# Final RMSNorm and output stores reworked into two token halves, the first half's norm overlapped with the last MLP unit

A Trainium2 kernel in raw Bass, reviewed for correctness before it was run.

## The reference

~~~python
import math
import jax, jax.numpy as jnp
from jax import lax
import numpy as np
D_MODEL = 1024
BATCH = 1
SEQ = 512
DEPTH = 2
DEC_BATCH = 8
DEC_SEQ = 4
PAST_LEN = 256
PAGE_SIZE = 128
N_A = DEPTH // 2
N_B = DEPTH - N_A
MEM_TOKENS = 256
MEM_HEADS = 4
MEM_HEAD_DIM = D_MODEL // 16
MEM_WIDTH = MEM_HEADS * MEM_HEAD_DIM
MIX_WIDTH = D_MODEL - MEM_WIDTH
POOL_WINDOWS = (2, 4, 8, 16)
POOL_GROUPS = len(POOL_WINDOWS)
GROUP_WIDTH = MIX_WIDTH // POOL_GROUPS
POOL_HIST = max(POOL_WINDOWS) - 1
DIFF_HEAD_DIM = 64
DIFF_HEADS = MIX_WIDTH // (2 * DIFF_HEAD_DIM)
DIFF_V_DIM = 2 * DIFF_HEAD_DIM
D_FF = 4 * D_MODEL
ROPE_THETA = 10000.0
Q_BLOCK = 128
RMS_EPS = 1e-6
NEG_INF = -1e30
kernel_name = "yoco_pool_diffattn_mem_decoder_step"
def rmsnorm(x, g):
    xf = x.astype(jnp.float32)
    y = xf * lax.rsqrt(jnp.mean(xf * xf, axis=-1, keepdims=True) + RMS_EPS)
    return (y * g.astype(jnp.float32)).astype(x.dtype)
def rope(x, pos):
    d = x.shape[-1]
    inv = 1.0 / (ROPE_THETA ** (jnp.arange(0, d, 2, dtype=jnp.float32) / d))
    ang = pos.astype(jnp.float32)[:, None] * inv[None, :]
    shape = (1, pos.shape[0]) + (1,) * (x.ndim - 3) + (d,)
    cos = jnp.concatenate([jnp.cos(ang), jnp.cos(ang)], axis=-1).reshape(shape)
    sin = jnp.concatenate([jnp.sin(ang), jnp.sin(ang)], axis=-1).reshape(shape)
    xf = x.astype(jnp.float32)
    rot = jnp.concatenate([-xf[..., d // 2:], xf[..., :d // 2]], axis=-1)
    return (xf * cos + rot * sin).astype(x.dtype)
def multi_scale_pool(u, pos):
    L = u.shape[1]
    c = jnp.cumsum(u.astype(jnp.float32), axis=1)
    outs = []
    for g, w in enumerate(POOL_WINDOWS):
        cg = c[:, :, g]
        prev = jnp.pad(cg, ((0, 0), (w, 0), (0, 0)))[:, :L]
        cnt = jnp.minimum(w, pos + 1).astype(jnp.float32)
        outs.append((cg - prev) / cnt[None, :, None])
    mean = jnp.stack(outs, axis=2)
    return (mean - u.astype(jnp.float32)).astype(u.dtype)
def diff_core(q, k, v, q_pos, k_pos, lam):
    s = jnp.einsum('bqhjd,bkhjd->bhjqk', q, k, preferred_element_type=jnp.float32) * (DIFF_HEAD_DIM ** -0.5)
    mask = k_pos[None, :] <= q_pos[:, None]
    s = jnp.where(mask[None, None, None], s, NEG_INF)
    p = jax.nn.softmax(s, axis=-1)
    a = p[:, :, 0] - lam * p[:, :, 1]
    return jnp.einsum('bhqk,bkhe->bqhe', a.astype(v.dtype), v)
def memory_attention(q, mk, mv):
    s = jnp.einsum('bqhd,bmhd->bhqm', q, mk, preferred_element_type=jnp.float32) * (MEM_HEAD_DIM ** -0.5)
    p = jax.nn.softmax(s, axis=-1)
    return jnp.einsum('bhqm,bmhd->bqhd', p.astype(mv.dtype), mv)
def trunk(x, pos, pool_hist, mem_k, mem_v, past_k, past_v, p):
    B, T, _ = x.shape
    pool_new = []
    k_new = v_new = k_all = v_all = None
    for l in range(DEPTH):
        if l == N_A:
            hk = rmsnorm(x, p['kv_norm'])
            k_new = rope((hk @ p['w_k']).reshape(B, T, DIFF_HEADS, 2, DIFF_HEAD_DIM), pos)
            v_new = (hk @ p['w_v']).reshape(B, T, DIFF_HEADS, DIFF_V_DIM)
            if past_k is None:
                k_all, v_all = k_new, v_new
            else:
                k_all = jnp.concatenate([past_k, k_new], axis=1)
                v_all = jnp.concatenate([past_v, v_new], axis=1)
        h = rmsnorm(x, p['norm1'][l])
        z = h @ p['w_in'][l]
        z_mix, z_mem = z[..., :MIX_WIDTH], z[..., MIX_WIDTH:]
        if l < N_A:
            u = z_mix.reshape(B, T, POOL_GROUPS, GROUP_WIDTH)
            if pool_hist is None:
                ext, pos_ext = u, pos
            else:
                hist = pool_hist[l].reshape(B, POOL_HIST, POOL_GROUPS, GROUP_WIDTH)
                ext = jnp.concatenate([hist, u], axis=1)
                pos_ext = jnp.concatenate([pos[0] - POOL_HIST + jnp.arange(POOL_HIST, dtype=pos.dtype), pos])
            pooled = multi_scale_pool(ext, pos_ext)[:, -T:]
            pool_new.append(ext[:, -POOL_HIST:].reshape(B, POOL_HIST, MIX_WIDTH))
            mix = jnp.einsum('btgc,gcd->btgd', pooled, p['w_pool'][l]).reshape(B, T, MIX_WIDTH) * p['pool_scale'][l]
        else:
            j = l - N_A
            lam_init = 0.8 - 0.6 * math.exp(-0.3 * l)
            lam = (jnp.exp(jnp.sum(p['lambda_q1'][j].astype(jnp.float32) * p['lambda_k1'][j].astype(jnp.float32)))
                   - jnp.exp(jnp.sum(p['lambda_q2'][j].astype(jnp.float32) * p['lambda_k2'][j].astype(jnp.float32)))
                   + lam_init)
            q = rope(z_mix.reshape(B, T, DIFF_HEADS, 2, DIFF_HEAD_DIM), pos)
            k_pos = jnp.arange(k_all.shape[1])
            if past_k is None and T % Q_BLOCK == 0 and T >= Q_BLOCK:
                nblk = T // Q_BLOCK
                qb = q.reshape(B, nblk, Q_BLOCK, DIFF_HEADS, 2, DIFF_HEAD_DIM).transpose(1, 0, 2, 3, 4, 5)
                pb = pos.reshape(nblk, Q_BLOCK)
                ob = lax.map(lambda a: diff_core(a[0], k_all, v_all, a[1], k_pos, lam), (qb, pb))
                o = ob.transpose(1, 0, 2, 3, 4).reshape(B, T, DIFF_HEADS, DIFF_V_DIM)
            else:
                o = diff_core(q, k_all, v_all, pos, k_pos, lam)
            o = rmsnorm(o, p['subln'][j]) * (1.0 - lam_init)
            mix = o.reshape(B, T, MIX_WIDTH)
        mem_out = memory_attention(z_mem.reshape(B, T, MEM_HEADS, MEM_HEAD_DIM), mem_k[l], mem_v[l]).reshape(B, T, MEM_WIDTH)
        x = x + jnp.concatenate([mix, mem_out], axis=-1) @ p['w_out'][l]
        h2 = rmsnorm(x, p['norm2'][l])
        x = x + jnp.square(jax.nn.relu(h2 @ p['w_mlp1'][l])) @ p['w_mlp2'][l]
    y = rmsnorm(x, p['final_norm'])
    return y, jnp.stack(pool_new, axis=0), k_new, v_new
def setup_inputs(seed: int = 0) -> dict:
    key = jax.random.key(seed)
    ks = jax.random.split(key, 32)
    f32 = jnp.float32
    n_pages = PAST_LEN // PAGE_SIZE
    n_used = DEC_BATCH * n_pages
    n_pool = n_used + n_used // 4
    page_table = jax.random.permutation(ks[0], n_pool)[:n_used].reshape(DEC_BATCH, n_pages).astype(jnp.int32)
    nrm = lambda k, s, sc: jax.random.normal(k, s, f32) * sc
    return {
        'x_prompt': nrm(ks[1], (BATCH, SEQ, D_MODEL), 1.0),
        'x_sample': nrm(ks[2], (DEC_BATCH, DEC_SEQ, D_MODEL), 1.0),
        'state_pool': nrm(ks[3], (N_A, DEC_BATCH, POOL_HIST, MIX_WIDTH), 1.0),
        'cache_mem_k': nrm(ks[4], (DEPTH, DEC_BATCH, MEM_TOKENS, MEM_HEADS, MEM_HEAD_DIM), 1.0),
        'cache_mem_v': nrm(ks[5], (DEPTH, DEC_BATCH, MEM_TOKENS, MEM_HEADS, MEM_HEAD_DIM), 1.0),
        'cache_k': nrm(ks[6], (n_pool, PAGE_SIZE, DIFF_HEADS, 2, DIFF_HEAD_DIM), 1.0),
        'cache_v': nrm(ks[7], (n_pool, PAGE_SIZE, DIFF_HEADS, DIFF_V_DIM), 1.0),
        'page_table': page_table,
        'mem_prompt': nrm(ks[8], (BATCH, MEM_TOKENS, D_MODEL), 1.0),
        'norm1': 1.0 + nrm(ks[9], (DEPTH, D_MODEL), 0.05),
        'norm2': 1.0 + nrm(ks[10], (DEPTH, D_MODEL), 0.05),
        'final_norm': 1.0 + nrm(ks[11], (D_MODEL,), 0.05),
        'kv_norm': 1.0 + nrm(ks[12], (D_MODEL,), 0.05),
        'mem_norm': 1.0 + nrm(ks[13], (D_MODEL,), 0.05),
        'w_in': nrm(ks[14], (DEPTH, D_MODEL, D_MODEL), D_MODEL ** -0.5),
        'w_out': nrm(ks[15], (DEPTH, D_MODEL, D_MODEL), D_MODEL ** -0.5),
        'w_mem_k': nrm(ks[16], (DEPTH, D_MODEL, MEM_WIDTH), D_MODEL ** -0.5),
        'w_mem_v': nrm(ks[17], (DEPTH, D_MODEL, MEM_WIDTH), D_MODEL ** -0.5),
        'w_pool': nrm(ks[18], (N_A, POOL_GROUPS, GROUP_WIDTH, GROUP_WIDTH), GROUP_WIDTH ** -0.5),
        'pool_scale': 1.0 + nrm(ks[19], (N_A, MIX_WIDTH), 0.1),
        'w_k': nrm(ks[20], (D_MODEL, MIX_WIDTH), D_MODEL ** -0.5),
        'w_v': nrm(ks[21], (D_MODEL, MIX_WIDTH), D_MODEL ** -0.5),
        'lambda_q1': nrm(ks[22], (N_B, DIFF_HEAD_DIM), 0.1),
        'lambda_k1': nrm(ks[23], (N_B, DIFF_HEAD_DIM), 0.1),
        'lambda_q2': nrm(ks[24], (N_B, DIFF_HEAD_DIM), 0.1),
        'lambda_k2': nrm(ks[25], (N_B, DIFF_HEAD_DIM), 0.1),
        'subln': 1.0 + nrm(ks[26], (N_B, DIFF_V_DIM), 0.05),
        'w_mlp1': nrm(ks[27], (DEPTH, D_MODEL, D_FF), D_MODEL ** -0.5),
        'w_mlp2': nrm(ks[28], (DEPTH, D_FF, D_MODEL), D_FF ** -0.5),
    }
def reference(x_prompt, x_sample, state_pool, cache_mem_k, cache_mem_v, cache_k, cache_v, page_table, mem_prompt,
              norm1, norm2, final_norm, kv_norm, mem_norm, w_in, w_out, w_mem_k, w_mem_v, w_pool, pool_scale,
              w_k, w_v, lambda_q1, lambda_k1, lambda_q2, lambda_k2, subln, w_mlp1, w_mlp2):
    p = dict(norm1=norm1, norm2=norm2, final_norm=final_norm, kv_norm=kv_norm, w_in=w_in, w_out=w_out,
             w_pool=w_pool, pool_scale=pool_scale, w_k=w_k, w_v=w_v, lambda_q1=lambda_q1, lambda_k1=lambda_k1,
             lambda_q2=lambda_q2, lambda_k2=lambda_k2, subln=subln, w_mlp1=w_mlp1, w_mlp2=w_mlp2)
    Bp, Tp, _ = x_prompt.shape
    Bs, Ts, _ = x_sample.shape
    hm = rmsnorm(mem_prompt, mem_norm)
    mem_k_prompt = jnp.einsum('bmd,lde->lbme', hm, w_mem_k).reshape(DEPTH, Bp, MEM_TOKENS, MEM_HEADS, MEM_HEAD_DIM)
    mem_v_prompt = jnp.einsum('bmd,lde->lbme', hm, w_mem_v).reshape(DEPTH, Bp, MEM_TOKENS, MEM_HEADS, MEM_HEAD_DIM)
    pos_p = jnp.arange(Tp, dtype=jnp.int32)
    y_prompt, pool_prompt, k_prompt, v_prompt = trunk(x_prompt, pos_p, None, mem_k_prompt, mem_v_prompt, None, None, p)
    n_pages = page_table.shape[1]
    past_k = cache_k[page_table].reshape(Bs, n_pages * PAGE_SIZE, DIFF_HEADS, 2, DIFF_HEAD_DIM)
    past_v = cache_v[page_table].reshape(Bs, n_pages * PAGE_SIZE, DIFF_HEADS, DIFF_V_DIM)
    pos_s = PAST_LEN + jnp.arange(Ts, dtype=jnp.int32)
    y_sample, pool_sample, k_sample, v_sample = trunk(x_sample, pos_s, state_pool, cache_mem_k, cache_mem_v, past_k, past_v, p)
    return (y_prompt, y_sample, pool_prompt, mem_k_prompt, mem_v_prompt, k_prompt, v_prompt, pool_sample, k_sample, v_sample)
_drawn_inputs = setup_inputs
def setup_inputs(seed=0):
    import zlib
    import numpy as np
    out = dict(_drawn_inputs(seed))
    spreads = {}
    factors = {'lambda_q1': 18.28,
     'lambda_k1': 64.0,
     'lambda_q2': 64.0,
     'lambda_k2': 64.0,
     'subln': 3.684}
    for name, (base, spread) in spreads.items():
        noise = np.random.default_rng([zlib.crc32(name.encode()), seed]).standard_normal(out[name].shape)
        drawn = base * np.exp(spread * noise) if base else spread * noise
        out[name] = __import__('jax').numpy.asarray(drawn.astype(out[name].dtype))
    for name, factor in factors.items():
        out[name] = (out[name] * factor).astype(out[name].dtype)
    return out
~~~

## The kernel before

This version passed the check below.

Parts that the change does not touch are left out, as marked.

~~~python
import concourse.bass as bass
from concourse import mybir
from contextlib import ExitStack
import math
import numpy as np
D = 1024
P = 128
KT = D // P
PROMPT, REQS, STEPS = 512, 8, 4
SAMPLE = REQS * STEPS
TOK = PROMPT + SAMPLE
HALF = TOK // 2
SLOTS = 3
SHIFT = 14.0
PAST, PAGE = 256, 128
PAGES = PAST // PAGE
MEM, MEM_PAIRS, HD = 256, 2, 64
MIXT = 6
HIST = 15
WINDOWS = (2, 4, 8, 16)
EXT = 16 + PROMPT + REQS * (HIST + STEPS)
HEADS = 6
QT = PROMPT // P
SCALE = 64 ** -0.5
EPS = 1e-6
NEG = -1e30
CLAMP, BIG, BIG_END = 1.6e18, 2.0 ** -68, 2.0 ** -8
SUB = 2.0 ** -8
LAM_INIT = 0.8 - 0.6 * math.exp(-0.3)
U_MEM, U_IN0, U_POOL, U_OUT0, U_MLP0 = 0, 8, 16, 22, 30
U_IN1, U_K, U_V, U_OUT1, U_MLP1 = 94, 102, 108, 114, 122
N_UNITS = 186
POOL_COLS = 3 * P
BLOCKS = 4
RAW, HL, PS, TS = 4, 2, 2, 4
IN_ORDER = [[6, 7, 4, 5, 3, 1, 2, 0],
            [6, 7, 0, 1, 2, 3, 4, 5]]
POOL_TILES = IN_ORDER[0][2:]
POOL_OUT = [3, 4, 5, 0, 1, 2]
R_MEM, R_IN0, R_MLP0, R_IN1, R_MLP1, R_FINAL = range(6)
G_MEM, G_IN0, G_MLP0, G_IN1, G_KV, G_MLP1, G_FINAL = range(7)
C_GAIN = 0
C_PSCALE = C_GAIN + 7 * KT
C_SUBLN = C_PSCALE + MIXT
C_LAM = C_SUBLN + 1
C_PARAM = C_LAM + 256
GROUP = 40
K_IDENT = 0
K_CAUSAL = K_IDENT + P
K_DMASK = K_CAUSAL + P
K_SEL = K_DMASK + 4 * SAMPLE
K_ROWJ = K_SEL + 2 * GROUP
K_INVW = K_ROWJ + 2
K_TAB = K_INVW + MIXT
K_CONST = K_TAB + MIXT * 16
DECODE_AT = (8, 12, 17, 23)
def attention_items(layer):
    items = [("mem", pr, i) for pr in range(MEM_PAIRS) for i in range(QT)]
    items.insert(1, ("memdec", 0, 0))
    items.insert(5, ("memdec", 1, 0))
    if layer == 1:
        heads = [("diff", h, i) for h in range(HEADS) for i in range(QT)]
        for c in range(REQS // 2):
            heads.insert(DECODE_AT[c], ("decode", c, 0))
        items += heads
    return items
ITEMS = attention_items(0) + attention_items(1)
L0_ITEMS = len(attention_items(0))
EARLY_HEADS = 4
EARLY = QT * EARLY_HEADS
Y_POOL = 3
FIRST_HEAD = 2 * L0_ITEMS
def build(nc, xT, memT, hist, params, consts, ropes, weights, memK, memV, cacheK, cacheV, pages,
          o_y, o_pool, o_memk, o_memv, o_k, o_v, o_pools, o_vs):
    F32, F32R, I32 = mybir.dt.float32, mybir.dt.float32r, mybir.dt.int32
    ALU, ACT, AX = mybir.AluOpType, mybir.ActivationFunctionType, mybir.AxisListType
    ctx = ExitStack()
    with ctx:
        base = nc.sbuf_base
        slab_bytes = 212800
        ctx.enter_context(nc.sbuf_tensor("slab", [P, slab_bytes // 4], F32))
        top = [(base + 31) // 32 * 32]
        end = base + slab_bytes
# ... lines 84 to 88 left out
        def place(name, shape, dt, at):
            return nc.alloc_sbuf_tensor_at(name, shape, dt, offset=at)
        def new(name, shape, dt=F32):
            return place(name, shape, dt, take(4 * math.prod(shape[1:])))
        X = new("residual", [P, KT, TOK])
        a_at, b_at = take(8 * KT * TOK), take(8 * KT * TOK)
        A = place("operand_a", [P, 2, KT, TOK], F32R, a_at)
        B = place("operand_b", [P, 2, KT, TOK], F32R, b_at)
        Z = new("projected", [P, KT, TOK])
        raw = new("weights_raw", [P, RAW, D])
        split = new("weights_split", [P, HL, 2, D], F32R)
        T = new("staging", [P, TS, TOK])
        sq_at = take(12 * TOK)
        SQ = place("squares", [P, 2, TOK], F32, sq_at)
# ... lines 103 to 129 left out
        O = place("attention_out", [P, 24, P], F32, b_at)
# ... lines 131 to 135 left out
        PT = [T[:, s, 0:512] for s in range(2)]
        ps = ctx.enter_context(nc.psum_tensor("psum", [P, 8, 512], F32))
        ident = con[:, K_IDENT:K_IDENT + P]
        causal = con[:, K_CAUSAL:K_CAUSAL + P]
        def gain(g, k):
            return par[:, C_GAIN + g * KT + k:C_GAIN + g * KT + k + 1]
        epsc, lam_n, gsub, sgn = tiny[:, 0:1], tiny[:, 1:2], tiny[:, 2:3], tiny[:, 3:4]
# ... lines 143 to 151 left out
        NS = MIXT * SAMPLE
        small = [T[:, 2 + i // 2, (i % 2) * NS:(i % 2) * NS + NS] for i in range(4)]
        def sem(name):
            return ctx.enter_context(nc.semaphore(name))
# ... lines 156 to 178 left out
        weighted, turned, copied = sem("weighted"), sem("turned"), sem("copied")
        mixed, drained = sem("mixed"), sem("drained")
        squared, clamped = sem("squared"), sem("clamped")
        new_mixed, new_added = sem("new_mixed"), sem("new_added")
        decode_mixed, decode_copied = sem("decode_mixed"), sem("decode_copied")
        memdec_mixed, memdec_copied = sem("memdec_mixed"), sem("memdec_copied")
        sub_mean = sem("sub_mean")
        sub_root, sub_rms, sub_mm = sem("sub_root"), sem("sub_rms"), sem("sub_mm")
        sub_sample = sem("sub_sample")
        sub_scaled, sub_turned = sem("sub_scaled"), sem("sub_turned")
        const_ready = sem("const_ready")
        lam_dot, lam_exp = sem("lam_dot"), sem("lam_exp")
        y_ready, y_pool_ready, y_scaled = sem("y_ready"), sem("y_pool_ready"), sem("y_scaled")
        stored = sem("stored")
        hid_sq = sem("hid_sq")
        v_stored, k_stored = sem("v_stored"), sem("k_stored")
        memk_stored, memv_stored = sem("memk_stored"), sem("memv_stored")
        pool_stored, pools_stored = sem("pool_stored"), sem("pools_stored")
        act_order, dve_order, pool_order = sem("act_order"), sem("dve_order"), sem("pool_order")
        lo_of = lambda k: slice(k * P, (k + 1) * P)
        class Order:
            def __init__(self, eng, s):
                self.eng, self.sem, self.n = eng, s, 0
            def step(self, ins):
                self.n += 1
                ins.then_inc(self.sem, 1)
            def settle(self):
                self.eng.wait_ge(self.sem, self.n)
            def chain(self, ins):
                self.step(ins)
                self.settle()
        def halves(ap):
            return ap.rearrange("p (a b) -> p a b", a=2)
        def unit_cols(u):
            return POOL_COLS if isinstance(u, int) and U_POOL <= u < U_OUT0 else D
        def unit_psum(j):
            return ps[:, 2 * (j % PS):2 * (j % PS) + 2, 0:HALF]
        chunks = ([("mem", 0, c) for c in range(4)] + [("mem", 1, c) for c in range(4)]
                  + [("page", 0, b) for b in range(REQS)])
        def chunk_ready(eng, loaded, n):
            done = 16 * (n // 2 + 1) if n < 8 else 16 * 4 + 32 * ((n - 8) // 2 + 1)
            eng.wait_ge(loaded[n % 2], done)
        def chunk_of(n):
            kind, a, _ = ITEMS[n]
            l = int(n >= L0_ITEMS)
            return 4 * l + 2 * a if kind == "memdec" else 8 + 2 * a
# ... lines 225 to 232 left out
        EARLY_DONE = FIRST_HEAD + ITEMS[FIRST_HEAD:].index(("diff", EARLY_HEADS - 1, QT - 1)) + 3
        DEC = [n for n, it in enumerate(ITEMS) if it[0] in ("memdec", "decode")]
        MEMDEC = [n for n, it in enumerate(ITEMS) if it[0] == "memdec"]
        def memdec_rows(n):
            return T[:, n % 2, MEM:2 * MEM]
        DECODE = [n for n, it in enumerate(ITEMS) if it[0] == "decode"]
# ... lines 239 to 242 left out
        def _(sp):
            def load(u, first):
                s = u % RAW
                if not first:
                    sp.wait_ge(weight_lo, u - RAW + 1)
                n = unit_cols(u)
                sp.dma_start(raw[:, s, 0:n], weights[u][:, 0:n]).then_inc(raw_loaded[s], 16)
            def load_units(a, b):
                while a < b and (a % RAW or a < RAW):
# ... lines 252 to 254 left out
                if turns > 1:
                    with sp.Fori(0, turns) as t:
                        for s in range(RAW):
                            u = t * RAW + (a + s)
                            sp.wait_ge(weight_lo, u - RAW + 1)
                            sp.dma_start(raw[:, s, :], weights[u]).then_inc(raw_loaded[s], 16)
                    a += turns * RAW
                while a < b:
                    load(a, False)
                    a += 1
            def load_chunks(n):
                at = DEC.index(n)
                if n == DEC[4]:
                    sp.wait_ge(k_roped, 1)
                    sp.wait_ge(q_roped, 1)
                c0 = chunk_of(n)
                for part, mem_part, pages_part, loaded, used in ((0, memK, cacheK, k_loaded, scored),
                                                                 (1, memV, cacheV, v_loaded, mixed)):
                    if at >= 1:
                        sp.wait_ge(used, DEC[at - 1] + 1)
                    for c in (c0, c0 + 1):
                        s = c % 2
                        kind, l, i = chunks[c]
                        if kind == "mem":
                            sp.dma_start(kv[:, s, part, 0:1024], mem_part[l, i]).then_inc(loaded[s], 16)
                        else:
                            for g in range(PAGES):
                                page = sp.value_load(pg[0:1, PAGES * i + g:PAGES * i + g + 1], min_val=0,
                                                     max_val=cacheK.shape[0] - 1)
                                sp.dma_start(kv[:, s, part, g * 768:(g + 1) * 768], pages_part[page])\
                                    .then_inc(loaded[s], 16)
            sp.dma_start(par[:, :], params).then_inc(par_loaded, 16)
            sp.dma_start(memX[:, 0:KT // 2, :], memT[:, 0:KT // 2, :]).then_inc(memx_loaded, 16)
            load_units(0, 1)
            sp.dma_start(memX[:, KT // 2:KT, :], memT[:, KT // 2:KT, :]).then_inc(memx_loaded_late, 16)
            load_units(1, 2)
            sp.dma_start(X[:, :, :], xT).then_inc(x_loaded, 16)
            load_units(2, 4)
            sp.dma_start(con[:, :], consts).then_inc(con_loaded, 16)
            sp.dma_start(pg[:, :], pages).then_inc(pg_loaded, 16)
            load_units(4, 12)
            sp.dma_start(histb[:, :, :, :], hist).then_inc(hist_loaded, 16)
            sp.wait_ge(norm_lo, KT)
            sp.wait_ge(sq_ready, KT)
            load_chunks(DEC[0])
            load_units(12, 16)
            load_chunks(DEC[1])
            load_units(16, U_OUT0)
            load_chunks(DEC[2])
            load_units(U_OUT0, U_K)
            load_chunks(DEC[3])
            load_units(U_K, U_K + 3)
            sp.wait_ge(mixed, DEC[3] + 1)
            sp.dma_start(rope[:, :, :], ropes).then_inc(rope_loaded, 16)
            load_units(U_K + 3, U_OUT1 + HL)
            sp.wait_ge(pg_loaded, 16)
            for n in DEC[4:]:
                load_chunks(n)
            load_units(U_OUT1 + HL, N_UNITS)
            for k in range(KT):
                if k < KT - Y_POOL:
                    sp.wait_ge(y_ready, k + 1)
                else:
                    sp.wait_ge(y_pool_ready, k - (KT - Y_POOL) + 1)
                sp.dma_start(o_y[:, k, :], Z[:, k, :]).then_inc(stored, 16)
            sp.wait_ge(stored, 16 * KT)
        @block.tensor
        def _(pe):
            def unit(u, j, act, kts=tuple(range(KT)), cols=TOK, ready=None, base_kt=0, first=False, mid=None, late=None):
                pe.wait_ge(weight_lo, u + 1)
                if not first:
                    pe.wait_ge(unit_out, u - PS + 1)
                n = cols // 2 if cols == TOK else cols
                for q, k in enumerate(kts):
                    if ready:
                        ready(k)
                    if mid and q == len(kts) // 2:
                        mid()
                    if late and q == 3 * len(kts) // 4:
                        late()
                    w = lambda r: split[:, j % HL, r, lo_of(k - base_kt)]
                    for wr, ar in ((0, 0), (0, 1), (1, 0)):
                        for hf in range(cols // n):
                            mm = pe.matmul(ps[:, 2 * (j % PS) + hf, 0:n], w(wr), act[:, ar, k, hf * n:(hf + 1) * n],
                                           start=(q == 0 and wr == 0 and ar == 0),
                                           stop=(q == len(kts) - 1 and wr == 1))
                mm.then_inc(unit_done, 1)
            def norm_sum(r, cols=TOK):
                last = r == R_FINAL
                pe.wait_ge(sq_summed, (KT - 1) * (r + 1) - last)
                n = cols // 2 if cols == TOK else cols
                for hf in range(cols // n):
                    mm = pe.matmul(ps[:, 6 + hf, 0:n], ones[:, :], sq_sum[:, hf * n:(hf + 1) * n],
                                   start=True, stop=not last)
                if last:
                    pe.wait_ge(sq_ready, KT * (r + 1))
                    for hf in range(2):
                        mm = pe.matmul(ps[:, 6 + hf, 0:n], ones[:, :], SQ[:, (KT - 1) % 2, hf * n:(hf + 1) * n],
                                       start=False, stop=True)
                mm.then_inc(norm_mm, 1)
            def normed(g):
                return lambda k: pe.wait_ge(norm_lo, KT * g + k + 1)
            def mlp(u0, h2, hidden, g, r, done):
                def block_(i, u, first):
                    for j in range(KT):
                        unit(u + j, u0 + j, h2, ready=normed(g) if first and j == 0 else None)
                        if first and j == 0:
                            norm_sum(r)
                    for j in range(KT):
                        ready = (lambda k: pe.wait_ge(hid_lo, i * KT + (done + k + 1))) if j == 0 else None
                        unit(u + (KT + j), u0 + j, hidden, ready=ready)
                block_(0, u0, True)
                for i in range(1, BLOCKS):
                    block_(i, u0 + 2 * KT * i, False)
            def scores(n):
                kind, a, i = ITEMS[n]
                l = int(n >= L0_ITEMS)
                sc = score_banks(n)
                if n >= FIRST_HEAD + SLOTS:
                    pe.wait_ge(exped, n - SLOTS + 1)
                elif n > FIRST_HEAD:
                    pe.wait_ge(exped, FIRST_HEAD)
                elif n:
                    pe.wait_ge(exped, n)
                if kind == "mem":
                    for hh in range(2):
# ... lines 381 to 534 left out
            for j in range(KT):
# ... lines 536 to 540 left out
                if j == 1:
                    pe.wait_ge(root_ready, 2)
                    for m in range(4):
                        for kt in range(2):
# ... lines 545 to 561 left out
            for j in range(KT):
# ... lines 563 to 566 left out
                if j == 2:
                    scores(L0_ITEMS + 1)
                    pe.wait_ge(root_ready, R_IN1 + 1)
                if j >= 3:
                    memory_step(L0_ITEMS, 2 * (j - 3) + 1)
# ... lines 572 to 574 left out
            for j in range(MIXT + 1):
                if j < MIXT:
                    unit(U_V + j, j, B)
                if j >= 1:
                    h = j - 1
                    if h == MIXT - 1:
                        pe.wait_ge(q_roped, 1)
                        pe.wait_ge(k_roped, 1)
                        pe.wait_ge(v_ready, h)
                        pe.wait_ge(unit_out, U_V + h)
                        scores(FIRST_HEAD)
                        scores(FIRST_HEAD + 1)
                    pe.wait_ge(unit_out, U_V + h + 1)
                    if h == 0:
                        pe.wait_ge(drained, FIRST_HEAD)
# ... lines 590 to 593 left out
                    pe.transpose(ps[0:SAMPLE, 5 + 2 * (h % 2), 0:P], T[:, h % TS, PROMPT:TOK], ident)\
                        .then_inc(v_turned, 1)
            pe.wait_ge(unit_out, U_OUT1)
            pe.wait_ge(v_ready, MIXT)
            attention(FIRST_HEAD, len(ITEMS))
            pe.wait_ge(drained, len(ITEMS))
            def turn_head(h):
                pe.wait_ge(sub_scaled, h + 1)
# ... lines 602 to 606 left out
            pe.wait_ge(squared, QT * HEADS + 1)
            pe.matmul(ps[:, 6, 0:NS], ones[:, :], SQ[:, 0, 0:NS], start=True, stop=True)
            pe.matmul(ps[:, 7, 0:NS], ones[:, :], SQ[:, 1, 0:NS], start=True, stop=True).then_inc(sub_mm, 1)
            for h in range(2, HEADS):
                turn_head(h)
            pe.wait_ge(cat_lo, 2)
            pe.wait_ge(mix_lo, MIXT + 4)
            def head_ready(k):
                if k in (3, 4, 5):
                    pe.wait_ge(mix_lo, MIXT + k + 2)
            for j in range(KT):
                unit(U_OUT1 + j, j, A, kts=(6, 7, 0, 1, 2, 3, 4, 5), ready=head_ready if j == 0 else None)
            mlp(U_MLP1, B, A, G_MLP1, R_MLP1, BLOCKS * KT)
            norm_sum(R_FINAL)
        @block.scalar
        def _(act):
            own = Order(act, act_order)
            def weight_high(u, s, turn_value, first=False):
                act.wait_ge(raw_loaded[s], turn_value)
                if not first:
                    act.wait_ge(unit_done, u - HL + 1)
                n = unit_cols(u)
                act.activation(split[:, s % HL, 0, 0:n], raw[:, s, 0:n], ACT.Copy).then_inc(weight_hi, 1)
            def high(u):
                if u < N_UNITS:
                    weight_high(u, u % RAW, 16 * (u // RAW + 1), u < HL)
            def norm_high(g, k, src, dst):
                act.activation(dst, src, ACT.Copy, scale=gain(g, k)).then_inc(norm_hi, 1)
            def square(r, k, src, cols):
                if k >= 2 or r:
                    act.wait_ge(sq_summed, (KT - 1) * r + (max(k - 2, 1) if k >= 2 else 0))
                act.activation(SQ[:, k % 2, 0:cols], src, ACT.Square).then_inc(sq_ready, 1)
            def root(r, cols=TOK):
                act.wait_ge(norm_mm, r + 1)
                if r == R_MEM:
                    act.activation(rms_mem[:, :], ps[:, 6, 0:MEM], ACT.Sqrt, bias=epsc, scale=1.0 / D)\
                        .then_inc(root_ready, 1)
                else:
                    act.activation(halves(rms[:, :]), ps[:, 6:8, 0:HALF], ACT.Sqrt, bias=epsc, scale=1.0 / D)\
                        .then_inc(root_ready, 1)
            def residual_tile(u, o, r, gs):
                act.wait_ge(unit_out, u + 1)
                for g, dst in gs:
                    norm_high(g, o, X[:, o, :], dst[:, 0, o, :])
                square(r, o, X[:, o, :], TOK)
            def mlp(u0, hidden, r, nr, gs):
                def turn(i, j):
                    return i * 64 + 16 * ((u0 + j + HL) // RAW + 1)
                for j in range(KT):
                    weight_high(u0 + j + HL, (u0 + j + HL) % RAW, turn(0, j))
                    if j == 0:
                        root(r)
                    act.wait_ge(unit_out, u0 + j + 1)
                    act.activation(hidden[:, 0, j, :], T[:, j % TS, :], ACT.Square).then_inc(hid_hi, 1)
                with act.Fori(0, BLOCKS - 1) as i:
                    u = i * (2 * KT) + u0
                    for j in range(KT, 2 * KT):
                        weight_high(u + (j + HL), (u0 + j + HL) % RAW, turn(i, j))
                    for j in range(KT):
                        act.wait_ge(unit_out, u + (2 * KT + j + 1))
                        act.activation(hidden[:, 0, j, :], T[:, j % TS, :], ACT.Square).then_inc(hid_hi, 1)
                        weight_high(u + (2 * KT + j + HL), (u0 + j + HL) % RAW, turn(i, 2 * KT + j))
                u = u0 + (BLOCKS - 1) * 2 * KT
                for j in range(KT):
                    residual_tile(u + KT + j, j, nr, gs)
                    high(u + KT + j + HL)
            def items_exp(n):
                kind, a, i = ITEMS[n]
                l = int(n >= L0_ITEMS)
                act.wait_ge(biased, n + 1)
                if n >= slots(n):
                    act.wait_ge(turned, n - slots(n) + 1)
                s, pr, sc = n % SLOTS, probs(n), score_banks(n)
                n_keys = {"mem": MEM, "memdec": MEM, "diff": (i + 1) * P, "decode": PAST + SAMPLE}[kind]
                for j in range(1 if kind in ("memdec", "decode") else 2):
                    ins = act.activation(pr[:, j, 0:n_keys], sc[:, j, 0:n_keys], ACT.Exp,
# ... lines 683 to 792 left out
            for j, o in enumerate(POOL_OUT):
                act.wait_ge(unit_done, U_POOL + j + 1)
                act.activation(halves(B[:, 0, o, :]), unit_psum(j), ACT.Copy,
                               scale=par[:, C_PSCALE + o:C_PSCALE + o + 1]).then_inc(out_hi, 1)
                high(U_POOL + j + HL)
            for j in range(KT):
# ... lines 799 to 830 left out
            def head_high(h):
                act.wait_ge(sub_turned, h + 1)
                act.activation(A[:, 0, h, 0:PROMPT], ps[:, h, :], ACT.Copy, scale=gsub).then_inc(mix_hi, 1)
            act.wait_ge(sub_mean, 2)
            act.wait_ge(squared, QT * HEADS)
            own.step(act.activation(SQ[:, 0, 0:NS], small[0], ACT.Square))
            act.activation(SQ[:, 1, 0:NS].rearrange("p (h t) -> p h t", h=MIXT), Z[:, 0:MIXT, PROMPT:TOK], ACT.Square,
                           scale=BIG).then_inc(squared, 1)
            act.wait_ge(sub_mean, 3)
            act.activation(rr[:, EARLY:], ss[:, EARLY:], ACT.Sqrt, bias=eps_sub, scale=SUB).then_inc(sub_root, 1)
            act.wait_ge(v_stored, 32)
            head_high(0)
            act.wait_ge(sub_mean, 4)
            act.activation(small[0], small[1], ACT.Sqrt, bias=eps_sub, scale=SUB).then_inc(sub_root, 1)
            for h in range(1, HEADS):
                head_high(h)
            act.wait_ge(sub_sample, 1)
            act.activation(A[:, 0, 0:MIXT, PROMPT:TOK], Z[:, 0:MIXT, PROMPT:TOK], ACT.Copy, scale=gsub)\
               .then_inc(mix_hi, 1)
            for j in range(KT):
                residual_tile(U_OUT1 + j, j, R_MLP1, [(G_MLP1, B)])
                high(U_OUT1 + j + HL)
            mlp(U_MLP1, A, R_MLP1, R_FINAL, [])
            root(R_FINAL)
        @block.vector
        def _(dve):
            own = Order(dve, dve_order)
            def weight_rest(u, s, first=False):
                dve.wait_ge(weight_hi, u + 1)
                n = unit_cols(u)
                dve.tensor_tensor(split[:, s % HL, 1, 0:n], raw[:, s, 0:n], split[:, s % HL, 0, 0:n].bitcast(F32),
                                  ALU.subtract).then_inc(weight_lo, 1)
            def rest(u):
                if u < N_UNITS:
                    weight_rest(u, u % RAW)
            def norm_rest(g, k, src, dst):
# ... lines 867 to 869 left out
            def pair_of(op, k, cols=TOK):
                return op[:, 0, k, 0:cols], op[:, 1, k, 0:cols]
            def inverse(r):
                dve.wait_ge(root_ready, r + 1)
                t = rms_mem[:, :] if r == R_MEM else rms[:, :]
                dve.reciprocal(t, t).then_inc(rms_ready, 1)
            def add_residual(u, j, o):
                dve.wait_ge(unit_done, u + 1)
                dve.tensor_tensor(halves(X[:, o, :]), unit_psum(j), halves(X[:, o, :]), ALU.add).then_inc(unit_out, 1)
            def out_units(u0, g, dst):
                for j in range(KT):
                    add_residual(u0 + j, u0 + j, j)
                    norm_rest(g, j, X[:, j, :], pair_of(dst, j))
                    rest(u0 + j + HL)
            def mlp(u0, r, g, dst):
                def hidden(u, j, n):
                    dve.wait_ge(unit_done, u + 1)
                    dve.wait_ge(hid_lo, n)
                    dve.scalar_tensor_tensor(out=halves(T[:, j % TS, :]), in0=unit_psum(j), scalar=0.0,
                                             in1=halves(rms[:, :]), op0=ALU.max, op1=ALU.mult).then_inc(unit_out, 1)
                n0 = BLOCKS * KT * (u0 == U_MLP1)
                inverse(r)
                dve.wait_ge(rms_ready, r + 1)
                for j in range(KT):
                    if j < TS:
                        dve.wait_ge(unit_done, u0 + j + 1)
                        dve.scalar_tensor_tensor(out=halves(T[:, j % TS, :]), in0=unit_psum(j), scalar=0.0,
                                                 in1=halves(rms[:, :]), op0=ALU.max, op1=ALU.mult).then_inc(unit_out, 1)
                    else:
                        hidden(u0 + j, j, n0 + j - TS + 1)
                    weight_rest(u0 + j + HL, (u0 + j + HL) % RAW)
                with dve.Fori(0, BLOCKS - 1) as i:
                    u = i * (2 * KT) + u0
                    for j in range(KT):
                        dve.wait_ge(unit_done, u + (KT + j + 1))
                        dve.wait_ge(unit_out, u + (j + 1 - KT))
                        dve.tensor_tensor(halves(X[:, j, :]), unit_psum(j), halves(X[:, j, :]), ALU.add)\
                           .then_inc(unit_out, 1)
                        weight_rest(u + (KT + j + HL), (u0 + KT + j + HL) % RAW)
                    for j in range(KT):
                        hidden(u + (2 * KT + j), j, i * KT + (n0 + KT + j - TS + 1))
                        weight_rest(u + (2 * KT + j + HL), (u0 + j + HL) % RAW)
                u = u0 + (BLOCKS - 1) * 2 * KT
                for j in range(KT):
                    dve.wait_ge(unit_out, u + j + 1 - KT)
                    add_residual(u + KT + j, j, j)
                    if g is not None:
                        norm_rest(g, j, X[:, j, :], pair_of(dst, j))
                    rest(u + KT + j + HL)
            def items_weight(n):
                kind, a, i = ITEMS[n]
                s, pr = n % SLOTS, probs(n)
                nj = 1 if kind in ("memdec", "decode") else 2
                dve.wait_ge(exped, n + 1)
                if n >= FIRST_HEAD + SLOTS:
                    dve.wait_ge(drained, n - SLOTS + 1)
# ... lines 926 to 1117 left out
            for j, o in enumerate(POOL_OUT):
                dve.wait_ge(out_hi, j + 1)
                dve.scalar_tensor_tensor(out=halves(B[:, 1, o, :]), in0=unit_psum(j),
                                         scalar=par[:, C_PSCALE + o:C_PSCALE + o + 1],
                                         in1=halves(B[:, 0, o, :].bitcast(F32)), op0=ALU.mult, op1=ALU.subtract)\
                   .then_inc(unit_out, 1)
                rest(U_POOL + j + HL)
            out_units(U_OUT0, G_MLP0, A)
            mlp(U_MLP0, R_MLP0, G_IN1, A)
            inverse(R_IN1)
            dve.wait_ge(rms_ready, R_IN1 + 1)
            dve.wait_ge(pool_stored, 16)
            for j in range(KT):
# ... lines 1131 to 1133 left out
                dve.tensor_tensor(halves(Z[:, IN_ORDER[1][j], :]), unit_psum(j), halves(rms[:, :]), ALU.mult)\
                   .then_inc(unit_out, 1)
                if j == 2:
                    memory_step(L0_ITEMS, "second")
# ... lines 1138 to 1142 left out
            for j in range(MIXT):
                dve.wait_ge(unit_done, U_K + j + 1)
                dve.tensor_tensor(halves(Kt[:, j, :]), unit_psum(j), halves(rms[:, :]), ALU.mult).then_inc(unit_out, 1)
                rest(U_K + j + HL)
            for j in range(MIXT):
# ... lines 1148 to 1150 left out
                dve.tensor_tensor(halves(T[:, j % TS, :]), unit_psum(j), halves(rms[:, :]), ALU.mult)\
                   .then_inc(unit_out, 1)
                rest(U_V + j + HL)
                if j == 0:
# ... lines 1155 to 1167 left out
            grid = lambda v: v.rearrange("p (h t) -> p h t", h=MIXT)
            dve.wait_ge(drained, len(ITEMS))
            dve.wait_ge(new_added, 1)
            dve.tensor_scalar(grid(small[0]), zs, CLAMP, -CLAMP, ALU.min, ALU.max).then_inc(sub_mean, 1)
# ... lines 1172 to 1182 left out
            for h in range(HEADS):
                if h == 3:
                    dve.wait_ge(mix_hi, 2 * MIXT + 1)
                    dve.scalar_tensor_tensor(out=A[:, 1, 0:MIXT, PROMPT:TOK], in0=zs, scalar=gsub,
                                             in1=A[:, 0, 0:MIXT, PROMPT:TOK].bitcast(F32), op0=ALU.mult,
                                             op1=ALU.subtract).then_inc(mix_lo, 1)
                dve.wait_ge(mix_hi, MIXT + h + 1)
                dve.scalar_tensor_tensor(out=A[:, 1, h, 0:PROMPT], in0=ps[:, h, :], scalar=gsub,
                                         in1=A[:, 0, h, 0:PROMPT].bitcast(F32), op0=ALU.mult, op1=ALU.subtract)\
                   .then_inc(mix_lo, 1)
            out_units(U_OUT1, G_MLP1, B)
            mlp(U_MLP1, R_MLP1, None, None)
            inverse(R_FINAL)
            dve.wait_ge(rms_ready, R_FINAL + 1)
            for k in range(KT - Y_POOL):
                dve.scalar_tensor_tensor(out=Z[:, k, :], in0=X[:, k, :], scalar=gain(G_FINAL, k), in1=rms[:, :],
                                         op0=ALU.mult, op1=ALU.mult).then_inc(y_ready, 1)
        @block.gpsimd
        def _(pool):
            own = Order(pool, pool_order)
            def sum_squares(r, cols=TOK):
                if r:
                    pool.wait_ge(norm_mm, r)
                for k in range(1, KT - (r == R_FINAL)):
                    pool.wait_ge(sq_ready, KT * r + k + 1)
                    if k >= 2:
                        pool.wait_ge(sq_summed, (KT - 1) * r + k - 1)
                    a = SQ[:, 0, 0:cols] if k == 1 else sq_sum[:, 0:cols]
                    pool.tensor_tensor(sq_sum[:, 0:cols], a, SQ[:, k % 2, 0:cols], ALU.add).then_inc(sq_summed, 1)
            def hidden_rest(hidden, j, n):
                pool.wait_ge(hid_hi, n)
                t = T[:, j % TS, :]
# ... lines 1215 to 1217 left out
                pool.tensor_tensor(hidden[:, 1, j, :], sq, hidden[:, 0, j, :].bitcast(F32), ALU.subtract)\
                    .then_inc(hid_lo, 1)
            def mlp(u0, hidden, r):
                n0 = BLOCKS * KT * (u0 == U_MLP1)
                with pool.Fori(0, BLOCKS) as i:
# ... lines 1223 to 1245 left out
            own.step(pool.memset(QbdM[:, :, :, :], 0.0))
            pool.memset(ones[:, :], 1.0).then_inc(const_ready, 1)
            sum_squares(R_MEM, MEM)
            sum_squares(R_IN0)
            pool.wait_ge(unit_out, 4)
            pool.dma_start(o_memk, memKT[:, :, :, :]).then_inc(memk_stored, 16)
            pool.wait_ge(unit_out, U_IN0 + 2)
            own.settle()
            query_blocks(0)
            pool.wait_ge(memv_ready, 2)
            pool.dma_start(o_memv, memVt[:, :, :, :]).then_inc(memv_stored, 16)
            for q, o in enumerate(POOL_TILES):
# ... lines 1258 to 1276 left out
                pool.tensor_copy(histb[:, o, :, :], reqs[:, :, STEPS:STEPS + HIST]).then_inc(window_ready, 1)
            pool.wait_ge(unit_out, U_POOL)
            pool.dma_start(o_pool, Z[:, 0:MIXT, PROMPT - HIST:PROMPT]).then_inc(pool_stored, 16)
            pool.wait_ge(window_ready, MIXT)
            pool.dma_start(o_pools, histb[:, :, :, :]).then_inc(pools_stored, 16)
            sum_squares(R_MLP0)
            mlp(U_MLP0, B, R_IN1)
            pool.wait_ge(unit_out, U_IN1 + 2)
            query_blocks(1)
            pool.wait_ge(unit_out, U_K)
            pool.wait_ge(mixed, DEC[3] + 1)
            rotate(q_swapped, Z)
# ... lines 1289 to 1297 left out
            pool.wait_ge(q_roped, 1)
            pool.wait_ge(unit_out, U_V)
            rotate(k_swapped, Kt)
            pool.wait_ge(unit_done, U_OUT1)
# ... lines 1302 to 1315 left out
            pool.wait_ge(k_roped, 1)
            pool.dma_start(o_k, Kt[:, :, :]).then_inc(k_stored, 16)
            for n, (kind, a, i) in enumerate(ITEMS):
                if kind == "diff":
                    k = QT * a + i
                    pool.wait_ge(drained, n + 1)
                    if k >= 2:
                        pool.wait_ge(squared, k - 1)
                    pool.tensor_scalar(SQ[:, 0, k % 2 * P:k % 2 * P + P], O[:, k, :], CLAMP, -CLAMP, ALU.min, ALU.max)\
                        .then_inc(clamped, 1)
            sum_squares(R_MLP1)
            mlp(U_MLP1, A, R_FINAL)
            for k in range(KT - Y_POOL, KT):
                pool.wait_ge(unit_out, N_UNITS - KT + k + 1)
                pool.tensor_scalar(Z[:, k, :], X[:, k, :], gain(G_FINAL, k), None, ALU.mult).then_inc(y_scaled, 1)
            pool.wait_ge(rms_ready, R_FINAL + 1)
            for i, k in enumerate(range(KT - Y_POOL, KT)):
                pool.wait_ge(y_scaled, i + 1)
                pool.tensor_tensor(Z[:, k, :], Z[:, k, :], rms[:, :], ALU.mult).then_inc(y_pool_ready, 1)
            for s, n in ((memk_stored, 16), (memv_stored, 16), (pool_stored, 16), (pools_stored, 16),
                         (v_stored, 32), (k_stored, 16)):
                pool.wait_ge(s, n)
    return nc
def _units(w):
    k, m = w.shape
    return w.reshape(k // P, P, m // P, P).transpose(2, 1, 0, 3).reshape(m // P, P, k)
def _lanes(v):
    return v.T.reshape(-1, P, v.shape[0]).transpose(1, 0, 2)
def _constants():
    c = np.zeros((P, K_CONST), np.float32)
    c[:, K_IDENT:K_IDENT + P] = np.eye(P)
# ... lines 1347 to 1363 left out
def _angles():
    inv = (1.0 / (np.float32(10000.0) ** (np.arange(0, HD, 2, dtype=np.float32) / np.float32(HD)))).astype(np.float32)
    pos = np.concatenate([np.arange(PROMPT), np.tile(PAST + np.arange(STEPS), REQS)]).astype(np.float32)
# ... lines 1367 to 1369 left out
def kernel(x_prompt, x_sample, state_pool, cache_mem_k, cache_mem_v, cache_k, cache_v, page_table, mem_prompt,
# ... lines 1371 to 1415 left out
    args = [nc.dram_tensor(k, v.shape, mybir.dt.from_np(v.dtype), kind="ExternalInput").ap() for k, v in arrays.items()]
    args += [nc.dram_tensor(f"out_{k}", s, mybir.dt.float32, kind="ExternalOutput").ap() for k, s in outs.items()]
# ... lines 1418 to 1432 left out
~~~

## The change

The kernel's tail is shortened by splitting the last output unit at token 256, so the final norm of the first half begins while the tensor engine still works on the second half. The sum of squares is taken with the square tiles as the stationary operand and a single ones column. Root and reciprocal then act on two or three columns with tokens on partitions, and a matmul against the identity spreads the result back over all partitions into PSUM. The vector engine scales every output row from that PSUM copy, and five larger stores replace eight per-row ones.

~~~diff
--- before.py
+++ after.py
@@ -67,9 +67,9 @@
 ITEMS = attention_items(0) + attention_items(1)
 L0_ITEMS = len(attention_items(0))
 EARLY_HEADS = 4
 EARLY = QT * EARLY_HEADS
-Y_POOL = 3
+Y_STORES = [(0, 0, 4), (0, 4, 8), (1, 0, 3), (1, 3, 6), (1, 6, 8)]
 FIRST_HEAD = 2 * L0_ITEMS
 def build(nc, xT, memT, hist, params, consts, ropes, weights, memK, memV, cacheK, cacheV, pages,
           o_y, o_pool, o_memk, o_memv, o_k, o_v, o_pools, o_vs):
     F32, F32R, I32 = mybir.dt.float32, mybir.dt.float32r, mybir.dt.int32
@@ -187,9 +187,10 @@
         sub_sample = sem("sub_sample")
         sub_scaled, sub_turned = sem("sub_scaled"), sem("sub_turned")
         const_ready = sem("const_ready")
         lam_dot, lam_exp = sem("lam_dot"), sem("lam_exp")
-        y_ready, y_pool_ready, y_scaled = sem("y_ready"), sem("y_pool_ready"), sem("y_scaled")
+        y_ready = sem("y_ready")
+        half_done, half_added, rms_spread = sem("half_done"), sem("half_added"), sem("rms_spread")
         stored = sem("stored")
         hid_sq = sem("hid_sq")
         v_stored, k_stored = sem("v_stored"), sem("k_stored")
         memk_stored, memv_stored = sem("memk_stored"), sem("memv_stored")
@@ -208,8 +209,18 @@
                 self.step(ins)
                 self.settle()
         def halves(ap):
             return ap.rearrange("p (a b) -> p a b", a=2)
+        CUT = 2 * P
+        STAT_AT = ((0, P), (2 * P, 3 * P, TOK - P))
+        def half(hf):
+            return slice(CUT, TOK) if hf else slice(0, CUT)
+        def half_cols(hf):
+            return TOK - CUT if hf else CUT
+        def half_stats(hf):
+            return rr[:, 3 * hf:3 * hf + len(STAT_AT[hf])]
+        def half_rms(hf):
+            return ps[:, 4 + hf, 0:half_cols(hf)]
         def unit_cols(u):
             return POOL_COLS if isinstance(u, int) and U_POOL <= u < U_OUT0 else D
         def unit_psum(j):
             return ps[:, 2 * (j % PS):2 * (j % PS) + 2, 0:HALF]
@@ -310,15 +321,12 @@
             sp.wait_ge(pg_loaded, 16)
             for n in DEC[4:]:
                 load_chunks(n)
             load_units(U_OUT1 + HL, N_UNITS)
-            for k in range(KT):
-                if k < KT - Y_POOL:
-                    sp.wait_ge(y_ready, k + 1)
-                else:
-                    sp.wait_ge(y_pool_ready, k - (KT - Y_POOL) + 1)
-                sp.dma_start(o_y[:, k, :], Z[:, k, :]).then_inc(stored, 16)
-            sp.wait_ge(stored, 16 * KT)
+            for hf, k0, k1 in Y_STORES:
+                sp.wait_ge(y_ready, KT * hf + k1)
+                sp.dma_start(o_y[:, k0:k1, half(hf)], Z[:, k0:k1, half(hf)]).then_inc(stored, 16)
+            sp.wait_ge(stored, 16 * len(Y_STORES))
         @block.tensor
         def _(pe):
             def unit(u, j, act, kts=tuple(range(KT)), cols=TOK, ready=None, base_kt=0, first=False, mid=None, late=None):
                 pe.wait_ge(weight_lo, u + 1)
@@ -339,34 +347,63 @@
                                            start=(q == 0 and wr == 0 and ar == 0),
                                            stop=(q == len(kts) - 1 and wr == 1))
                 mm.then_inc(unit_done, 1)
             def norm_sum(r, cols=TOK):
-                last = r == R_FINAL
-                pe.wait_ge(sq_summed, (KT - 1) * (r + 1) - last)
+                pe.wait_ge(sq_summed, (KT - 1) * (r + 1))
                 n = cols // 2 if cols == TOK else cols
                 for hf in range(cols // n):
                     mm = pe.matmul(ps[:, 6 + hf, 0:n], ones[:, :], sq_sum[:, hf * n:(hf + 1) * n],
-                                   start=True, stop=not last)
-                if last:
-                    pe.wait_ge(sq_ready, KT * (r + 1))
-                    for hf in range(2):
-                        mm = pe.matmul(ps[:, 6 + hf, 0:n], ones[:, :], SQ[:, (KT - 1) % 2, hf * n:(hf + 1) * n],
-                                       start=False, stop=True)
+                                   start=True, stop=True)
                 mm.then_inc(norm_mm, 1)
+            def final_norm(hf):
+                pe.wait_ge(sq_summed, (KT - 1) * (R_FINAL + 1) - 1)
+                pe.wait_ge(sq_ready, KT * (R_FINAL + 1) + hf)
+                for c, t in enumerate(STAT_AT[hf]):
+                    at = ps[:, 6 + hf, c:c + 1]
+                    pe.matmul(at, sq_sum[:, t:t + P], ones[:, 0:1], start=True, stop=False)
+                    mm = pe.matmul(at, SQ[:, (KT - 1) % 2, t:t + P], ones[:, 0:1], start=False, stop=True)
+                mm.then_inc(norm_mm, 1)
+            def final_spread(hf):
+                pe.wait_ge(rms_ready, R_FINAL + hf + 1)
+                for c, t in enumerate(STAT_AT[hf]):
+                    new = c * P
+                    skip = half(hf).start + new - t
+                    mm = pe.matmul(ps[:, 4 + hf, new:new + P - skip], half_stats(hf)[:, c:c + 1].to_broadcast([P, P]),
+                                   ident[:, skip:P], start=True, stop=True)
+                mm.then_inc(rms_spread, 1)
+            def final_unit(u, j, act):
+                pe.wait_ge(weight_lo, u + 1)
+                pe.wait_ge(unit_out, u - PS + 1)
+                for hf in range(2):
+                    for k in range(KT):
+                        if hf == 1 and k == KT // 2:
+                            final_norm(0)
+                        if hf == 1 and k == KT - 1:
+                            final_spread(0)
+                        for wr, ar in ((0, 0), (0, 1), (1, 0)):
+                            mm = pe.matmul(ps[:, 2 * (j % PS) + hf, 0:half_cols(hf)], split[:, j % HL, wr, lo_of(k)],
+                                           act[:, ar, k, half(hf)], start=(k == 0 and wr == 0 and ar == 0),
+                                           stop=(k == KT - 1 and wr == 1))
+                    mm.then_inc(half_done, 1)
+                final_norm(1)
+                final_spread(1)
             def normed(g):
                 return lambda k: pe.wait_ge(norm_lo, KT * g + k + 1)
-            def mlp(u0, h2, hidden, g, r, done):
-                def block_(i, u, first):
+            def mlp(u0, h2, hidden, g, r, done, final=False):
+                def block_(i, u, first, last=False):
                     for j in range(KT):
                         unit(u + j, u0 + j, h2, ready=normed(g) if first and j == 0 else None)
                         if first and j == 0:
                             norm_sum(r)
                     for j in range(KT):
                         ready = (lambda k: pe.wait_ge(hid_lo, i * KT + (done + k + 1))) if j == 0 else None
-                        unit(u + (KT + j), u0 + j, hidden, ready=ready)
+                        if last and j == KT - 1:
+                            final_unit(u + (KT + j), u0 + j, hidden)
+                        else:
+                            unit(u + (KT + j), u0 + j, hidden, ready=ready)
                 block_(0, u0, True)
                 for i in range(1, BLOCKS):
-                    block_(i, u0 + 2 * KT * i, False)
+                    block_(i, u0 + 2 * KT * i, False, final and i == BLOCKS - 1)
             def scores(n):
                 kind, a, i = ITEMS[n]
                 l = int(n >= L0_ITEMS)
                 sc = score_banks(n)
@@ -615,10 +652,9 @@
                 if k in (3, 4, 5):
                     pe.wait_ge(mix_lo, MIXT + k + 2)
             for j in range(KT):
                 unit(U_OUT1 + j, j, A, kts=(6, 7, 0, 1, 2, 3, 4, 5), ready=head_ready if j == 0 else None)
-            mlp(U_MLP1, B, A, G_MLP1, R_MLP1, BLOCKS * KT)
-            norm_sum(R_FINAL)
+            mlp(U_MLP1, B, A, G_MLP1, R_MLP1, BLOCKS * KT, True)
         @block.scalar
         def _(act):
             own = Order(act, act_order)
             def weight_high(u, s, turn_value, first=False):
@@ -666,9 +702,9 @@
                         act.wait_ge(unit_out, u + (2 * KT + j + 1))
                         act.activation(hidden[:, 0, j, :], T[:, j % TS, :], ACT.Square).then_inc(hid_hi, 1)
                         weight_high(u + (2 * KT + j + HL), (u0 + j + HL) % RAW, turn(i, 2 * KT + j))
                 u = u0 + (BLOCKS - 1) * 2 * KT
-                for j in range(KT):
+                for j in range(KT - (nr == R_FINAL)):
                     residual_tile(u + KT + j, j, nr, gs)
                     high(u + KT + j + HL)
             def items_exp(n):
                 kind, a, i = ITEMS[n]
@@ -850,9 +886,15 @@
             for j in range(KT):
                 residual_tile(U_OUT1 + j, j, R_MLP1, [(G_MLP1, B)])
                 high(U_OUT1 + j + HL)
             mlp(U_MLP1, A, R_MLP1, R_FINAL, [])
-            root(R_FINAL)
+            act.wait_ge(sq_summed, (KT - 1) * R_FINAL + KT - 3)
+            for hf in range(2):
+                act.wait_ge(half_added, hf + 1)
+                act.activation(SQ[:, (KT - 1) % 2, half(hf)], X[:, KT - 1, half(hf)], ACT.Square).then_inc(sq_ready, 1)
+                act.wait_ge(norm_mm, R_FINAL + hf + 1)
+                act.activation(half_stats(hf), ps[:, 6 + hf, 0:len(STAT_AT[hf])], ACT.Sqrt, bias=epsc, scale=1.0 / D)\
+                   .then_inc(root_ready, 1)
         @block.vector
         def _(dve):
             own = Order(dve, dve_order)
             def weight_rest(u, s, first=False):
@@ -909,9 +951,9 @@
                     for j in range(KT):
                         hidden(u + (2 * KT + j), j, i * KT + (n0 + KT + j - TS + 1))
                         weight_rest(u + (2 * KT + j + HL), (u0 + j + HL) % RAW)
                 u = u0 + (BLOCKS - 1) * 2 * KT
-                for j in range(KT):
+                for j in range(KT - (u0 == U_MLP1)):
                     dve.wait_ge(unit_out, u + j + 1 - KT)
                     add_residual(u + KT + j, j, j)
                     if g is not None:
                         norm_rest(g, j, X[:, j, :], pair_of(dst, j))
@@ -1191,13 +1233,31 @@
                                          in1=A[:, 0, h, 0:PROMPT].bitcast(F32), op0=ALU.mult, op1=ALU.subtract)\
                    .then_inc(mix_lo, 1)
             out_units(U_OUT1, G_MLP1, B)
             mlp(U_MLP1, R_MLP1, None, None)
-            inverse(R_FINAL)
-            dve.wait_ge(rms_ready, R_FINAL + 1)
-            for k in range(KT - Y_POOL):
-                dve.scalar_tensor_tensor(out=Z[:, k, :], in0=X[:, k, :], scalar=gain(G_FINAL, k), in1=rms[:, :],
-                                         op0=ALU.mult, op1=ALU.mult).then_inc(y_ready, 1)
+            last = KT - 1
+            def add_half(hf):
+                dve.wait_ge(half_done, hf + 1)
+                dve.tensor_tensor(X[:, last, half(hf)], ps[:, 2 * (last % PS) + hf, 0:half_cols(hf)], X[:, last, half(hf)],
+                                  ALU.add).then_inc(half_added, 1)
+            def inverse_half(hf):
+                dve.wait_ge(root_ready, R_FINAL + hf + 1)
+                dve.reciprocal(half_stats(hf), half_stats(hf)).then_inc(rms_ready, 1)
+            def scale_rows(hf, k0, k1):
+                dve.wait_ge(rms_spread, hf + 1)
+                dve.wait_ge(half_added, hf + 1)
+                for k in range(k0, k1):
+                    dve.scalar_tensor_tensor(out=Z[:, k, half(hf)], in0=X[:, k, half(hf)], scalar=gain(G_FINAL, k),
+                                             in1=half_rms(hf), op0=ALU.mult, op1=ALU.mult).then_inc(y_ready, 1)
+            dve.wait_ge(unit_out, N_UNITS - KT)
+            add_half(0)
+            inverse_half(0)
+            scale_rows(0, 0, 2)
+            add_half(1)
+            scale_rows(0, 2, 5)
+            inverse_half(1)
+            scale_rows(0, 5, KT)
+            scale_rows(1, 0, KT)
         @block.gpsimd
         def _(pool):
             own = Order(pool, pool_order)
             def sum_squares(r, cols=TOK):
@@ -1324,15 +1384,8 @@
                     pool.tensor_scalar(SQ[:, 0, k % 2 * P:k % 2 * P + P], O[:, k, :], CLAMP, -CLAMP, ALU.min, ALU.max)\
                         .then_inc(clamped, 1)
             sum_squares(R_MLP1)
             mlp(U_MLP1, A, R_FINAL)
-            for k in range(KT - Y_POOL, KT):
-                pool.wait_ge(unit_out, N_UNITS - KT + k + 1)
-                pool.tensor_scalar(Z[:, k, :], X[:, k, :], gain(G_FINAL, k), None, ALU.mult).then_inc(y_scaled, 1)
-            pool.wait_ge(rms_ready, R_FINAL + 1)
-            for i, k in enumerate(range(KT - Y_POOL, KT)):
-                pool.wait_ge(y_scaled, i + 1)
-                pool.tensor_tensor(Z[:, k, :], Z[:, k, :], rms[:, :], ALU.mult).then_inc(y_pool_ready, 1)
             for s, n in ((memk_stored, 16), (memv_stored, 16), (pool_stored, 16), (pools_stored, 16),
                          (v_stored, 32), (k_stored, 16)):
                 pool.wait_ge(s, n)
     return nc
~~~

## The check

The check is the build for the chip, then a run in the instruction-level simulator with its race detector on. The run must end, and the outputs must be finite and agree with the reference within bounds. The ways it can end:

A. it passes
B. a data race: two accesses to the same memory (SBUF, PSUM or DRAM) that nothing orders, a PSUM bank conflict among them
C. a semaphore race: a wait that different increments can meet, or an increment or clear that is not ordered with a wait and can change what the wait sees
D. deadlock or hang: instructions wait on each other for ever, whether the build finds the cycle, the simulator stops, or the run times out
E. NaN or inf turns up in an output or on the way
F. wrong values: finite, but they differ from the reference by more than the check allows
G. a read of memory that was never written or still holds another tile's data, or an access out of bounds
H. the build refuses the kernel: no space, an operand or instruction that the hardware rules do not allow, or a check of the builder such as low-precision accumulation
I. the chip stops the program with an error

## The review, before the run

**Counts (KT=8, R_FINAL=5, N_UNITS=186).**
- `sq_summed`: five norms of 7 plus 6 for the last give 41. `final_norm` waits for (8-1)*6-1 = 41.
- `sq_ready`: 40, plus 7 from `residual_tile` (j now 0..6), gives 47. The half squares make 48 and 49, and the waits are 48+hf.
- `norm_mm`, `root_ready` and `rms_ready` each stand at 5 before the tail and go to 6 and 7. The waits are `R_FINAL + hf + 1`.
- `y_ready` runs 1..8 for half 0 and 9..16 for half 1. The stores wait for 4, 8, 11, 14 and 16. `stored` ends at 80 = 16*5.
- `unit_out` and `unit_done` now stop at 185. No wait for 186 remains in the code shown: the pool's waits are removed, and `weight_high` for unit 185 needs 184. The skipped j=7 `high`/`rest` would have been unit 187, a no-op.

**Deadlock.** The chain for half 0 is:
- PE half 0, then `half_done` 1;
- DVE `add_half(0)`, then ACT square (48);
- PE `final_norm(0)` at k=4 of half 1;
- ACT Sqrt, DVE reciprocal, then PE `final_spread(0)` at k=7.

Only then does DVE wait for `half_done` 2, and PE reaches that without further help from DVE. The `sq_summed` 41 wait needs unit 184, which was issued before `final_unit`. Half 1 follows the same chain, so no cycle exists.

**PSUM banks.**
- The last unit has j=129, so its halves lie in banks 2 and 3. DVE reads `2 * (last % PS) + hf`, the same banks. DVE reads bank 2 while PE fills bank 3.
- Banks 2 and 3 were last used by unit 183, covered by `unit_out` ≥ 184.
- Banks 6 and 7 were last read by `root(R_MLP1)`, which lies earlier on ACT than the square PE waits for.
- Banks 4 and 5 were last read when heads 4 and 5 were evacuated. PE waits for `mix_lo` up to 13 in `head_ready`.
- DVE may read bank 4 while PE spreads into bank 5, which are different banks.

**Accumulation bits.** By the Trainium skill's "PSUM — Partial Sum Buffer", a start clears written-bits over the bank but keeps data. In `final_norm` each column's two-matmul group closes before the next column starts. The spread uses single-matmul groups. The open group in bank 3 shares no bank with either.

**Indices.**
- `final_norm` gives out[m] = sum over partitions of the squares of token t+m. Half 1 uses t = 256, 384 and 416.
- In the spread the skips are 0, 0 and 256+256-416 = 96. The last piece has 32 columns, tokens 512..543. The widths total 256 and 288.
- `half_stats` uses `rr[:, 0:2]` and `rr[:, 3:6]`, which are disjoint. All columns read were written.

**Buffer reuse.**
- `SQ[:, 1]` is rewritten after `sq_summed` 40, when the pool has consumed k=5. The second half square writes columns 256.. while PE reads 0..255.
- `add_half` on `X[:, 7]` waits for `unit_out` 178, past its previous add (unit 169).
- DVE reads of `X[:, 0:7]` are ordered through `rms_spread`, PE, pool and ACT back to `unit_out` 185. `X[:, 7]` is covered by `half_added`.
- Z rows 5..7 are now written by DVE. Their last readers fed attention or `A`, the operand of the `U_OUT1` units, which the PE and DVE waits follow.
- Stores and later DVE writes of Z interleave but share no bytes. The old code already had such strided neighbours unordered: the sample columns of `A` beside `A[:, 0, h, 0:PROMPT]`.

**Operands.**
- `SQ` is plain F32 and was already multiplied with `ones`, so the swapped roles keep fp32.
- The stationary `to_broadcast([P, P])` has column step 0. "TensorE: Matmul & The Clock Gate" in the Trainium skill lists a range for fast weight load that includes 0, and that mode does not apply to fp32.
- `scale_rows` takes one PSUM tensor input.
- Numerically it remains sqrt(sum/D+eps), a reciprocal and two multiplies. The identity product only adds zeros to finite values.

**Least trusted place.** The step-0 stationary operand in `final_spread`, together with the reuse of `rr`, whose placement is not shown. By that point most buffers are dead, so only an overlap with live data such as `A`, `split`, `SQ`, `X`, `Z` or the constants would hurt.

Chances: A 0.82, B 0.06, C 0.02, D 0.02, E 0.01, F 0.03, G 0.01, H 0.03, I 0.00.

Forecast: A.

## The result

The version passed the check. It also gave the right result on a Trainium2 chip.

## Why

The run settles the whole: the build, the simulator with its race detector and a Trainium2 chip all accepted this version. No earlier try and no run with a part left out is shown. The reasons below are therefore read from the code, and each slip named is not run.

**The two-way handshake inside the last unit.** PE reaches `final_spread(0)` at k = 7 of half 1, before that half's `half_done`. It waits there for `rms_ready` 6. DVE runs `add_half(0)`, `inverse_half(0)`, `scale_rows(0, 0, 2)` and only then `add_half(1)`, which waits for `half_done` 2. The increment PE needs comes earlier in DVE's code than DVE's own wait on PE's second half. With `add_half(1)` ahead of `inverse_half(0)`, PE would wait for an increment behind DVE's wait, and DVE for one behind PE's wait.

**The retired counts.** The last unit increments `half_done`, not `unit_done`, and DVE increments `half_added`, not `unit_out`. Both old counters stop at 185. ACT and DVE shorten their final loops to match: `range(KT - (nr == R_FINAL))` and `range(KT - (u0 == U_MLP1))`. Had ACT kept eight trips, `residual_tile` would wait for `unit_out` 186, which nothing reaches. The weights of unit 185 are prepared at j = 5 (170 + 8 + 5 + 2), so the shorter loops lose none.

**The squares slot.** The k = 5 and k = 7 squares share `SQ[:, 1]`. ACT waits for `sq_summed` 35 + 5 = 40, the increment of the pool add that reads k = 5. A wait of 39 would let ACT overwrite data still being read. PE's two waits, `sq_summed` 41 and `sq_ready` 48 + hf, cover the sum over k = 0..6 and the half square.

**Accumulation in one bank.** Two or three one-column groups share bank 6 or 7. A start clears the written-bits of the whole bank but leaves its data. In `final_norm` each column's start matmul is directly followed by its stop matmul, so no group is open at the next start. Issuing all starts first would make the later additions to the earlier columns overwrite, which drops the sum over k = 0..6 there.

**Bank separation.** The last unit has j = 129, so it uses banks 2 and 3. DVE's `last % PS` is 1, the same pair. DVE reads bank 2 while PE fills bank 3, and reads bank 4 while PE may write bank 5. The earlier heads in banks 4 and 5 are evacuated before `head_ready` passes `mix_lo` 13.

**The overlapping last block.** Half 1 holds 288 tokens, and its third block starts at `TOK - P` = 416. The spread uses `skip` = 256 + 256 - 416 = 96 and writes 32 columns, tokens 512 to 543. With a skip of 0 the columns from 256 on would carry the scales of tokens from 416 on.

**The scale itself.** With the statistic broadcast as stationary and the identity as moving operand, output column n receives the value of token `t + skip + n` on every partition. The other products add zeros to a finite value.

**The output stores.** DVE writes half 0 in row order 0..7 and then half 1, so `y_ready` of `KT * hf + k1` means exactly that those rows exist.

What stays open in the text: the placement of `rr`, and the pool lines that call `sum_squares(R_FINAL)`, are left out above. The pass shows only that they fit together.

## On a chip

A simulator pass leaves open how the engines overlap in real time: the Trainium skill's page "PSUM — Partial Sum Buffer" says that two engines meeting in one bank and quadrant raise an error on silicon, without arbitration or stall. Here the chip gave the right result, which supports the bank split and the stationary operand with column step 0. How much timing margin remains rests on nothing shown.

## The review in hindsight

The forecast of A was right. The step that decided it was walking the half 0 chain through PE, DVE and ACT, ending with "Only then does DVE wait for `half_done` 2, and PE reaches that without further help from DVE." The other half of the work was the counter totals: 41, 48 and 49, 6 and 7, and 185 for the retired pair.

One statement describes the timing wrongly. "The second half square writes columns 256.. while PE reads 0..255" cannot occur. In ACT's loop the wait `act.wait_ge(norm_mm, R_FINAL + hf + 1)` of the first trip stands before the second square, so PE has finished reading by then. The access is ordered as well as disjoint, and the conclusion is unaffected.

The place it trusted least, the step-0 stationary operand and the reuse of `rr`, did no harm in the simulator or on the chip.

## What to carry to other kernels

When the last trip of a loop moves to its own code with its own semaphores, compute the new final value of every old counter and look for any wait above it. When two engines exchange work in the middle of a unit, list each engine's waits and increments in code order and check that no increment an engine waits for stands behind a wait that can be met, directly or through a third engine, only after that engine has passed its own wait. When several small accumulation groups share a PSUM bank and a quadrant, check that each closes before the next start, since a start clears the bits of the whole bank in every quadrant it writes.
